# A change to a kernel

A Trainium2 kernel in Tile. Each change is traced through the code before it is run; then its result is given, and at the end why.

## The inputs

From the reference program:

~~~python
D_MODEL = 1024
BATCH = 1
SEQ = 512
DEPTH = 1
CTX_LEN = 256
GRID_W = 64
D_MIX = D_MODEL
GLA_WIDTH = D_MIX // 2
GLA_HEADS = 4
GLA_DK = 64
GLA_DV = GLA_WIDTH // GLA_HEADS
GLA_QK = GLA_HEADS * GLA_DK
GLA_RANK = 16
GLA_GATE_NORM = 16.0
GLA_CHUNK = 64
S5_WIDTH = D_MIX - GLA_WIDTH
S5_CH = 16
S5_GROUPS = S5_WIDTH // S5_CH
S5_STATE = 64
N_EXPERTS = 32
TOP_K = 4
D_FF = D_MODEL
SWIGLU_ALPHA = 1.702
SWIGLU_LIMIT = 7.0
MOE_BLOCK = 128
EPS = 1e-6
IN_SPLITS = (GLA_QK, 2 * GLA_QK, 2 * GLA_QK + GLA_WIDTH, 2 * GLA_QK + 2 * GLA_WIDTH,
             2 * GLA_QK + 2 * GLA_WIDTH + 2 * GLA_RANK)
IN_COLS = IN_SPLITS[-1] + S5_WIDTH
kernel_name = "hybrid_gla_s5_moe_prefix_dit"
_first_inputs = setup_inputs
_narrow_inputs = setup_inputs
~~~

The reference program's inputs, by name, type and shape:

~~~text
x: float32 [1, 512, 1024]
c: float32 [1, 1024]
ctx: float32 [1, 256, 1024]
c_ctx: float32 [1024]
ada_w: float32 [1, 1024, 6144]
ada_b: float32 [1, 6144]
norm_mix_w: float32 [1, 1024]
w_in: float32 [1, 1024, 2080]
gla_lr_up: float32 [1, 2, 16, 256]
gla_lr_bias: float32 [1, 2, 256]
gla_norm_w: float32 [1, 128]
s5_lam_re: float32 [1, 2, 32, 64]
s5_lam_im: float32 [1, 2, 32, 64]
s5_log_dt: float32 [1, 2, 32]
s5_b_re: float32 [1, 2, 32, 64, 16]
s5_b_im: float32 [1, 2, 32, 64, 16]
s5_c_re: float32 [1, 2, 32, 16, 64]
s5_c_im: float32 [1, 2, 32, 16, 64]
s5_d: float32 [1, 512]
glu_w: float32 [1, 512, 512]
glu_b: float32 [1, 512]
w_out: float32 [1, 1024, 1024]
norm_ffn_w: float32 [1, 1024]
router_w: float32 [1, 1024, 32]
router_b: float32 [1, 32]
exp_w_gu: float32 [1, 32, 1024, 2048]
exp_b_gu: float32 [1, 32, 2048]
exp_w_down: float32 [1, 32, 1024, 1024]
exp_b_down: float32 [1, 32, 1024]
final_norm_w: float32 [1024]
~~~

## The kernel

This version passes the check below. Parts that the changes do not touch are left out, as marked.

~~~python
import math
from contextlib import ExitStack
import numpy as np
import concourse.bass as bass
import concourse.tile as tile
from concourse import mybir
from concourse._compat import with_exitstack
F32 = mybir.dt.float32
F32R = mybir.dt.float32r
BF = mybir.dt.bfloat16
I32 = mybir.dt.int32
I16 = mybir.dt.int16
U32 = mybir.dt.uint32
AF = mybir.ActivationFunctionType
OP = mybir.AluOpType
AX = mybir.AxisListType
PSUM = bass.MemoryType.PSUM
D = 1024
L = 512
LC = 256
P = 128
KT = D // P
EPS = 1e-6
PI = math.pi
C1 = 6.28125
C2 = 0.0019350051879882812
C3 = 2 * PI - C1 - C2
MAGIC = 1.5 * 2.0 ** 23
PLACES = 13
ORDER = (12, 2, 6, 0, 1, 4, 7, 5, 3, 9, 8, 10, 11)
NSLOT2 = 2
# ... lines 32 to 42 stand in the diff
def hybrid_layer_kernel(ctx, tc, I, out, tap=None, stage=99):
    nc = tc.nc
    if tap is None:
        tap = lambda *a: None
    keep_ = ctx.enter_context(tc.tile_pool(name="keep", bufs=1))
    S = ctx.enter_context(tc.tile_pool(name="slots", bufs=1))
    dram = ctx.enter_context(tc.tile_pool(name="dram", bufs=1, space=bass.MemoryType.DRAM))
    H = ctx.enter_context(tc.tile_pool(name="halves", bufs=1))
    pro = ExitStack()
    psum = pro.enter_context(tc.tile_pool(name="psum", bufs=1, space=PSUM))
    consts = pro.enter_context(tc.tile_pool(name="consts", bufs=1))
    W = pro.enter_context(tc.tile_pool(name="whalves", bufs=1))
    small = pro.enter_context(tc.tile_pool(name="small", bufs=2))
    V = nc.vector
    def place(n, name, shape=(P, 2048), dt=F32):
        return S.tile(list(shape), dt, name=name, tag=f"n{n}")
    def half(n, name, shape=(P, 1024), dt=F32):
        return H.tile(list(shape), dt, name=name, tag=f"h{n}")
    def whalf(name, shape=(P, 1024), dt=F32, n=None):
        if n is None:
            return W.tile(list(shape), dt, name=name, tag="w", bufs=HALVES["w"])
        return W.tile(list(shape), dt, name=name, tag=f"w{n}")
    def work(name, shape=(P, 512), dt=F32):
        return small.tile(list(shape), dt, name=name, tag="t2k", bufs=4)
    def bank(name):
        return psum.tile([P, 512], F32, name=name, tag="b", bufs=6)
    sides_ = [0]
    def side(name, n=None):
        if n is None:
            sides_[0] ^= 1
            n = sides_[0]
        return psum.tile([P, 512], F32, name=name, tag=f"c{n}")
    ident = keep_.tile([P, P], F32, name="ident")
# ... lines 76 to 82 left out
    V.tensor_reduce(eye16, ident.rearrange("p (g c) -> p c g", c=16), AX.X, OP.add)
    restart = consts.tile([P, 512], F32, name="restart")
    nc.gpsimd.memset(restart, 1.0)
    nc.gpsimd.memset(restart.rearrange("p (c t) -> p c t", t=P)[:, :, 0:1], 0.0)
    keep = consts.tile([P, 2, P], I32, name="keep")
    for z in range(2):
        V.tensor_scalar(keep[:, z], io, 0.0, None, OP.is_gt if z == 0 else OP.is_lt)
    def transpose(ps, src, k=P):
        nc.tensor.transpose(ps, src, ident[:k, :k])
# ... lines 92 to 103 stand in the diff
    nc.scalar.dma_start(rows[32:40], I["norm_mix_w"].rearrange("o (r p) -> (o r) p", p=P))
    lamr = consts.tile([64, 64], F32, name="lamr")
# ... lines 106 to 129 stand in the diff
    xc = [xcs[:, 4 * j:4 * j + 4] for j in range(2)]
    win = I["w_in"][0].rearrange("(k p) n -> p k n", p=P)
    def load(name, src):
        ws = []
        for j in range(src.shape[1] // 2):
            w = whalf(f"{name}_w{j}", (P, 2, 512))
            nc.sync.dma_start(w, src[:, 2 * j:2 * j + 2])
            ws.append(w)
# ... lines 138 to 204 stand in the diff
            def col(c0):
# ... lines 206 to 270 stand in the diff
        eng.tensor_tensor(tmp, a[1], b[1], op=OP.mult)
        eng.tensor_tensor(o[0], o[0], tmp, op=OP.subtract)
# ... lines 273 to 285 stand in the diff
            transpose(pb[:, c * 32:(c + 1) * 32], bv[:, c], 32)
# ... lines 287 to 294 stand in the diff
            a = a[:, :, ::-1]
        if channel_first:
            return a.rearrange("p g (o k) -> p g o k", o=1).to_broadcast([P, n, 16, 8])
        return a.rearrange("p g (k o) -> p g k o", o=1).to_broadcast([P, n, 8, 16])
    def over_powers(m, d, channel_first, g0=0, n=16):
        a = m[:, d * 16 + g0:d * 16 + g0 + n]
        if channel_first:
            return a.rearrange("p g (c o) -> p g c o", o=1).to_broadcast([P, n, 16, 8])
        return a.rearrange("p g (o c) -> p g o c", o=1).to_broadcast([P, n, 8, 16])
    wt = {}
    def chunk_weights(d):
        pr_, pi_ = powers(0, d, d == 1, 0, True), powers(1, d, d == 1, 0, True)
# ... lines 307 to 312 stand in the diff
                t = work("wtmp", (P, 4, 16, 8))
# ... lines 314 to 337 stand in the diff
        for j in range(2):
            cl.append([place(3 + 4 * j + r, f"cl{j}{r}", (P, 2, 8, 8, 16)) for r in range(2)])
            for d in range(2):
                g0 = j * 8
                c0, c1 = over_powers(cc_[0], d, False, g0, 8), over_powers(cc_[1], d, False, g0, 8)
                pr0, pi0 = powers(0, d, d == 0, 1, False, g0, 8), powers(1, d, d == 0, 1, False, g0, 8)
                for o, a, b, op in ((cl[j][0][:, d], pr0, pi0, (0, 1)), (cl[j][1][:, d], pr0, pi0, (1, 0))):
                    m0, m1 = ((c0, pr0), (c1, pi0)) if op[0] == 0 else ((c1, pr0), (c0, pi0))
                    for g in range(0, 8, 4):
                        gs = slice(g, g + 4)
                        cd = work("wtmp", (P, 4, 8, 16))
                        V.tensor_tensor(o[:, gs], m0[0][:, gs], m0[1][:, gs], op=OP.mult)
                        V.tensor_tensor(cd, m1[0][:, gs], m1[1][:, gs], op=OP.mult)
                        V.tensor_tensor(o[:, gs], o[:, gs], cd, op=OP.add if op[0] == 0 else OP.subtract)
    def lags():
        for j in range(2):
            lag = work("lag", (P, 2, 15, 16))
            pl = side("plag")
            for ti in range(2):
                def out_(q):
                    return pl[32 * q:32 * q + 32, ti * 240:(ti + 1) * 240], ti * 4 + q, j * 8 + ti * 4 + q
                for d in range(2):
                    for r in range(2):
                        for q in range(4):
                            o, gl_, gp = out_(q)
                            w8 = cl[j][r][:, d, gl_].rearrange("p k c -> p (k c)")
                            src = w8[:, 0:112] if d == 0 else w8[:, 16:128]
                            dst = o[:, 128:240] if d == 0 else o[:, 0:112]
                            nc.tensor.matmul(dst, bd[r][:, d * 16 + gp], src, start=(r == 0), stop=(r == 1),
                                             skip_group_check=True)
# ... lines 368 to 373 left out
            nc.scalar.activation(lag.rearrange("p t k c -> p (t k c)"), pl[:, :480], AF.Copy)
            for ti in range(2):
                t = j * 2 + ti
                V.scalar_tensor_tensor(lag[:, ti, 7], eye16, cols[:, 40 + t:41 + t], lag[:, ti, 7], op0=OP.mult, op1=OP.add)
            nc.sync.dma_start(ld[j * 256:(j + 1) * 256].rearrange("(t q) k -> q t k", q=P), lag.rearrange("p t k c -> p t (k c)"))
    def distances(j):
        TZ.append(place(9 + j, f"TZ{j}", (P, 16, P)))
        tz = TZ[j].rearrange("(c s) g n -> s c g n", s=8)
        for s_ in range(8):
# ... lines 383 to 432 stand in the diff
        return xcs[:, k, lo:lo + n]
    def unit(w, h, o, opens, lhs, rhs):
        for kk in range(2):
            k = 2 * h + kk
            nc.tensor.matmul(o, lhs(k, w[:, kk]), rhs(k, w[:, kk]), start=opens and k == 0, stop=k == KT - 1,
                             skip_group_check=True)
    def project(name, c0, outs, also=None):
        for h in range(4):
            w = wcols(name, c0, h)[0]
# ... lines 442 to 448 left out
        return wk
    pu = [bank(f"pu{t}") for t in range(4)]
    puc = [bank(f"puc{t}") for t in range(2)]
    outs = []
# ... lines 453 to 495 stand in the diff
    udc = dram.tile([512, LC], F32, name="udc")
    with tc.high_priority():
      for t in range(4):
        uT = work("uT")
# ... lines 500 to 510 stand in the diff
        nc.sync.dma_start(U[j][:, :, 64:96], udc[f].rearrange("(g c) (s w) -> (c s) g w", c=16, s=8))
    tap("U0", U[0])
    XV = keep_.tile([P, 16, 2, 2, 65], F32, name="XV", tag="xv")
    vt = []
    def chunk_inputs(h):
# ... lines 516 to 522 stand in the diff
                for r in range(2):
                    for g2 in range(2):
                        nc.tensor.matmul(pv[g2 * 64:(g2 + 1) * 64, (d * 2 + r) * 96:(d * 2 + r + 1) * 96],
                                         wt[d][r][:, gp, g2 * 64:(g2 + 1) * 64], U[g2][:, gp, :],
                                         start=True, stop=True)
            pvv = pv[:, :384].rearrange("p (d r w) -> p d r w", d=2, r=2)
            nc.scalar.activation(bass.AP(tensor=XV.tensor, offset=XV.offset + gp * 260 + 1,
                                         ap=[list(XV.ap[0]), [129, 2], [65, 2], [1, 64]]), pvv[..., 0:64], AF.Copy)
# ... lines 531 to 570 left out
    nc.scalar.activation(kc2, kc2, AF.Exp, scale=1.0 / 16)
    qd, kd = {}, {}
    sc = consts.tile([P, 2, 2, 4, 3], F32, name="sc")
    for z in range(2):
# ... lines 575 to 577 left out
        cv = cum.rearrange("p h (c t) -> p h c t", t=P)
        mid, last = (63, 127) if z == 0 else (64, 0)
# ... lines 580 to 588 left out
        nc.scalar.activation(kd[z], cum, AF.Exp, scale=-1.0 / 16)
    se = consts.tile([P, 2, 2, 4, 3], F32, name="se")
    nc.scalar.activation(se, sc, AF.Exp, scale=1.0 / 16)
    outs = []
    for t in range(4):
        outs.append((pk[t], True, colsl(t), lambda k, wk: hlat(k)))
        if t >= 2:
# ... lines 596 to 602 stand in the diff
        nc.scalar.activation(kT[:, t], pk[2 + t], AF.Copy)
    nc.scalar.activation(kcT.rearrange("p h t -> p (h t)"), pkc, AF.Copy)
    nc.sync.dma_start(gq[:, 0:2], qT)
    nc.sync.dma_start(gq[:, 2:4], kT)
    for z in range(2):
        V.tensor_tensor(kc2[:, z], kc2[:, z], kcT, op=OP.mult)
    for z in range(2):
        qdl = V.tensor_tensor(qd[z], qd[z], qT, op=OP.mult)
        kdl = V.tensor_tensor(kd[z], kd[z], kT, op=OP.mult)
    def pairs(n, d, g0, ng):
        w, m = 16 >> n, 1 << n
        cv = vt[d][:, g0:g0 + ng].rearrange("p g r (c b) -> p g r c b", b=2 * m)
# ... lines 615 to 617 left out
        V.tensor_tensor(ta, first, re, op=OP.mult)
        V.tensor_tensor(tb, first[:, :, ::-1], im, op=OP.mult)
        V.tensor_tensor(second, second, ta, op=OP.add)
        V.tensor_tensor(second, second, tb, op=OP.add)
# ... lines 622 to 633 left out
    def spread(d, g0, ng, first, step, swap=False):
# ... lines 635 to 643 left out
        V.tensor_tensor(ta, spread(d, 0, 16, src, step), re, op=OP.mult)
        V.tensor_tensor(tb, spread(d, 0, 16, src, step, True), im, op=OP.mult)
        V.tensor_tensor(to, to, ta, op=OP.add)
        return V.tensor_tensor(to, to, tb, op=OP.add)
# ... lines 648 to 653 left out
        src, dst = xv(n, 64 - n), xv(n + 8, 56 - n)
        sa = small.tile([P, 16, 2, 2], F32, name="sa")
        sb = small.tile([P, 16, 2, 2], F32, name="sb")
        V.tensor_tensor(sa, src, lr64, op=OP.mult)
        V.tensor_tensor(sb, src[:, :, :, ::-1], lx64, op=OP.mult)
        V.tensor_tensor(sa, sa, sb, op=OP.add)
        V.tensor_tensor(dst, sa, dst, op=OP.add)
# ... lines 661 to 668 left out
    outs = []
    for t in range(6):
        outs.append((pv[t], True, (lambda k, wk, t=t: hlat(k, t * P, P) if t < 4 else hctx(k, (t - 4) * P, P)), weights))
# ... lines 672 to 695 left out
        pb = bank("pkt")
# ... lines 697 to 739 left out
    bias = bias_parts(tc, dram, I, whalf, work)
# ... lines 741 to 790 left out
        sq_, rs = head_norm(ov)
# ... lines 792 to 836 left out
    ordered.enter_context(tc.manual_schedule(engines={mybir.EngineType.SP}))
# ... lines 838 to 882 left out
    R = route_constants(tc, mt, io, ident)
# ... lines 884 to 902 left out
        sq = work("sq2", (P, 512), BF)
# ... lines 904 to 906 left out
        pb = bank("pgl")
# ... lines 908 to 929 left out
        nc.scalar.activation(z_, pz, AF.Sigmoid, bias=cols[:, 48 + b:49 + b])
        V.tensor_tensor(s5T[:, b], z_, yg[:, b], op=OP.mult)
    ordered.close()
    h2d = dram.tile([L, D], F32, name="h2d")
    acc = dram.tile([L, D], F32, name="acc")
    for t in range(4):
        nc.sync.dma_start(x1[t], I["x"][0, t * P:(t + 1) * P])
    A2, B2 = half(4, "A2"), half(5, "B2")
    brow_(B2, 1)
    brow_(A2, 2)
# ... lines 940 to 949 stand in the diff
    lg = R["lg"]
    def marks_():
        return small.tile([P, NE, 4], F32, name="oh", bufs=1)
    nt = [{} for t in range(4)]
    def begun(t):
        nt[t]["m0"] = small.tile([P, 1], F32, name=f"m0{t}", bufs=1)
        V.tensor_scalar(nt[t]["m0"], ss2[t][:, 0:1], 1.0 / D, EPS, OP.mult, OP.add)
    def stat(t):
        ms, rt = [small.tile([P, 1], F32, name=name) for name in ("ms", "rt")]
# ... lines 959 to 961 left out
    def norm(t):
        ms, rt = nt[t]["root"]
        r0, e = [small.tile([P, 1], F32, name=name) for name in ("r0", "e")]
        V.reciprocal(r0, rt)
        V.scalar_tensor_tensor(e, r0, ms, r0, op0=OP.mult, op1=OP.mult)
        V.tensor_scalar(e, e, -0.5, 1.5, OP.mult, OP.add)
        nt[t]["rs"] = small.tile([P, 1], F32, name="rs")
        V.tensor_tensor(nt[t]["rs"], r0, e, op=OP.mult)
# ... lines 970 to 1000 left out
    ordered.enter_context(tc.manual_schedule(engines={getattr(mybir.EngineType, o) for o in ORD}))
# ... lines 1002 to 1057 left out
NE = 32
# ... lines 1059 to 1063 left out
def route_constants(tc, mt, io, ident):
    nc = tc.nc
    V = nc.vector
    at = [0]
# ... lines 1068 to 1082 left out
    R = {}
# ... lines 1084 to 1114 left out
    V.scalar_tensor_tensor(qcol, mul, float(L), qcol, op0=OP.mult, op1=OP.add)
# ... lines 1116 to 1145 left out
    V = tc.nc.vector
# ... lines 1147 to 1152 left out
    V.tensor_copy(R["mb"][:, t], R["mask"][:, t])
def places(tc, R, bank):
    nc = tc.nc
    V = nc.vector
    mb, mask, one, posm = [R[k] for k in ("mb", "mask", "one", "posm")]
# ... lines 1158 to 1171 left out
    V = nc.vector
# ... lines 1173 to 1177 left out
    V.tensor_tensor(e4, e4, es.to_broadcast([P, 4, 4]), op=OP.mult)
# ... lines 1179 to 1188 left out
def moe_phase(ctx, tc, I, out, place, half, dram, transpose, R, x1, h2d, acc, modd):
    nc = tc.nc
    V = nc.vector
    psum = ctx.enter_context(tc.tile_pool(name="psm", bufs=1, space=PSUM))
    def bank(tag, bufs=1):
        return psum.tile([P, 512], F32, name=tag, tag=tag, bufs=bufs)
    rest = bank("rest")
    mc = ctx.enter_context(tc.tile_pool(name="mc", bufs=1))
    cnt, cnti, posm, tv, iot, pid, ie = [R[k] for k in ("cnt", "cnti", "posm", "tv", "iot", "pid", "ie")]
    qcol, emod, mul, bparts, eqe, uno, tok = [R[k] for k in ("qcol", "emod", "mul", "bparts", "eqe", "uno", "tok")]
    mw = ctx.enter_context(tc.tile_pool(name="mw", bufs=2))
    S2 = ctx.enter_context(tc.tile_pool(name="slots2", bufs=NSLOT2))
    turns = [0]
    def ring(name, shape=(P, 2048), dt=F32, at=None):
# ... lines 1203 to 1208 left out
        return S2.tile(list(shape), dt, name=name, tag="s")
# ... lines 1210 to 1250 left out
    def table(pm, tve, early=False):
# ... lines 1252 to 1261 left out
        a = mw.tile([P, 2], F32, name="a_")
# ... lines 1263 to 1272 left out
        V.tensor_tensor(a, tk, mul, op=OP.mult)
# ... lines 1274 to 1282 left out
        for s, (src, n, c0, c1) in enumerate(((h22, 2 * L, 0, 512), (h24, 4 * L, 512, 768))):
# ... lines 1284 to 1290 left out
    def turn(name, src, paired=False):
        blocks = src.rearrange("p (m r j) -> p m j r", r=P, j=2) if paired else src.rearrange("p (m j r) -> p m j r", r=P, j=2)
        o = mw.tile([P, 6, P], F32, name=name, bufs=1)
        for c0, c1 in ((0, 4), (4, 6)):
            pb = bank("turn", 2)
            for i in range(c0, c1):
                transpose(pb[:, (i - c0) * P:(i - c0 + 1) * P], blocks[:, i // 2, i % 2])
            nc.scalar.activation(o[:, c0:c1].rearrange("p b r -> p (b r)"), pb[:, :(c1 - c0) * P], AF.Copy)
        return o
# ... lines 1300 to 1327 left out
        sg = mw.tile([P, 256], F32, name="sgm")
        V.tensor_scalar(at, pg[:, 0:256], 7.0, None, OP.min)
        nc.scalar.activation(sg, at, AF.Sigmoid, scale=1.702)
        V.tensor_scalar(li, pg[:, 256:512], 7.0, -7.0, OP.min, OP.max)
        V.scalar_tensor_tensor(at, li, 1.0, at, op0=OP.add, op1=OP.mult)
        V.tensor_tensor(at, at, sg, op=OP.mult)
# ... lines 1334 to 1361 left out
        ps = slice(p * 64, (p + 1) * 64)
# ... lines 1363 to 1379 left out
        for s, (dst, n, src) in enumerate(((acc2, 2 * L, y), (acc4, 4 * L, yr))):
# ... lines 1381 to 1383 left out
    def add(i, ps, first, second, start=True):
        t, q = divmod(i, 2)
        ts = slice(t * P, (t + 1) * P)
# ... lines 1387 to 1391 left out
    def up(xT, gu, e96, when=None, between={}, pieces=1):
        on_pe = when(nc.tensor) if when else None
        at = mw.tile([P, 768], F32, name="at", bufs=1)
# ... lines 1395 to 1419 left out
        xn = gather(1, tabs[1][0])
    xT = turn("xT", x0_)
# ... lines 1422 to 1439 left out
        V.tensor_tensor(cme, cme, more, op=OP.mult)
# ... lines 1441 to 1451 left out
    ordered.enter_context(tc.manual_schedule(engines={mybir.EngineType.PE}))
# ... lines 1453 to 1471 left out
        at = up(xT, gus.pop(e), e96s[e], when(e), between, PIECES[min(e, 2)])
# ... lines 1473 to 1487 left out
    ss = mc.tile([P, 4, 2], F32, name="ssf")
# ... lines 1489 to 1498 left out
    ordered.enter_context(tc.manual_schedule(engines={getattr(mybir.EngineType, o) for o in ("PE", "DVE", "Activation")}))
# ... lines 1500 to 1505 left out
        ps = bank(tags[i], 2 if tags[i][0] == "t" else 1)
# ... lines 1507 to 1527 left out
            pm = mw.tile([P, 4, 1], F32, name="pm", bufs=1)
# ... lines 1529 to 1549 left out
    rs = rstd(nc, mc, st, D)
# ... lines 1551 to 1556 left out
def rstd(nc, pool, ss, n):
    return rstd_inv(nc, pool, *rstd_root(nc, pool, ss, n))
def rstd_root(nc, pool, ss, n):
    w = ss.shape[1]
    ms = pool.tile([P, w], F32, name="ms")
# ... lines 1562 to 1570 left out
    nc.vector.tensor_tensor(e, r0, ms, op=OP.mult)
    nc.vector.tensor_tensor(e, e, r0, op=OP.mult)
    nc.vector.tensor_scalar(e, e, -0.5, 1.5, OP.mult, OP.add)
    rs = pool.tile([P, w], F32, name="rs")
    nc.vector.tensor_tensor(rs, r0, e, op=OP.mult)
# ... lines 1576 to 1594 left out
~~~

## The check

Each version is built for the chip and then run in the instruction-level simulator with its race detector on. The run must end, and the outputs must be finite and agree with the reference within bounds. A version can fail by a data race, a semaphore race, a deadlock, NaN or inf, wrong values, a read of memory that it has not written, or a refusal by the build. The simulator fills memory that was never written with NaN and refuses most reads of bytes that still belong to an earlier tile. Tile gives a tile its slot at its first write; tiles of one tag take their slots in the order in which the code first writes them, while other ready work may be reordered; a deadlock over slots is found when the kernel is built.

## Change 1, to the kernel above

~~~diff
--- before.py
+++ after.py
@@ -32,11 +32,10 @@
 NHALF = 6
 HALVES = {"w": 3}
 STEEP = 640.0
-AFTER = (1, 2, 3, 4)
-LOW0 = 7
-LOW1 = 17
-COND0 = 9
-COND = 2
+ADA1 = (7, 8, 9, 10)
+LOW = 20
+COND0 = 12
+CHUNK0 = 14
 def raw(t, offset, dims):
     return bass.AP(tensor=t.tensor, offset=t.offset + offset, ap=[list(d) for d in dims])
 @with_exitstack
@@ -92,12 +91,6 @@
     NR, NR2 = 40, 12
     rows = consts.tile([NR, P], F32, name="rows")
     rows2 = consts.tile([NR2, P], F32, name="rows2")
-    xt = []
-    for i in range(6):
-        t = half(i, f"xt{i}")
-        src = I["x"][0, i * P:(i + 1) * P] if i < 4 else I["ctx"][0, (i - 4) * P:(i - 3) * P]
-        nc.sync.dma_start(t, src)
-        xt.append(t)
     nc.scalar.dma_start(rows[0:8], I["c"].rearrange("o (r p) -> (o r) p", p=P))
     nc.scalar.dma_start(rows[8:16], I["c_ctx"].rearrange("(r p) -> r p", p=P))
     nc.scalar.dma_start(rows[16:32], I["ada_b"][:, 0:2 * D].rearrange("o (r p) -> (o r) p", p=P))
@@ -106,24 +99,10 @@
     lami = consts.tile([64, 64], F32, name="lami")
     ldt = consts.tile([64, 1], F32, name="ldt")
     nc.gpsimd.dma_start(ldt, I["s5_log_dt"].rearrange("o d (g a) -> (o d g) a", a=1))
+    nc.gpsimd.dma_start(lamr, I["s5_lam_re"].rearrange("o d g p -> (o d g) p"))
     nc.gpsimd.dma_start(lami, I["s5_lam_im"].rearrange("o d g p -> (o d g) p"))
-    nc.gpsimd.dma_start(lamr, I["s5_lam_re"].rearrange("o d g p -> (o d g) p"))
-    for g2 in range(2):
-        nc.gpsimd.dma_start(rows2[0:4].rearrange("t (q g c) -> t g q c", q=4, g=2)[:, g2],
-                            I["s5_d"][0, g2 * 256:(g2 + 1) * 256].rearrange("(t q c) -> t q c", t=4, q=4))
-    nc.gpsimd.dma_start(rows2[4:8], I["gla_lr_bias"].rearrange("o z (r p) -> (o z r) p", p=P))
-    nc.gpsimd.dma_start(rows2[8:12], I["glu_b"].rearrange("o (r p) -> (o r) p", p=P))
     brows = keep_.tile([32, 2, 2048], F32, name="brows", tag="xv")
-    for r, bn in enumerate(("s5_b_re", "s5_b_im")):
-        for d in range(2):
-            nc.scalar.dma_start(brows[d * 16:(d + 1) * 16, r].rearrange("q (h n) -> q h n", h=2),
-                                I[bn][0, d].rearrange("(h q) p c -> q h (p c)", h=2))
-    crow = [place(11 + r, f"crow{r}", (32, 16, 2, 64)) for r in range(2)]
-    def output_rows():
-        for r, cn in enumerate(("s5_c_re", "s5_c_im")):
-            for d in range(2):
-                for g2 in range(2):
-                    nc.sync.dma_start(crow[r][d * 16:(d + 1) * 16, :, g2], I[cn][0, d, g2 * 16:(g2 + 1) * 16])
+    crow = [place(11 + r, f"crow{r}", (32, 2, 16, 64)) for r in range(2)]
     t32s = whalf("t32s", (64, 16, 64))
     xn = [place(j, f"xn{j}", (P, 4, L)) for j in range(2)]
     xcs = place(2, "xc", (P, KT, LC))
@@ -138,67 +117,120 @@
         return ws
     def wcols(name, c0, h):
         return load(f"{name}{h}", win[:, 2 * h:2 * h + 2, c0:c0 + 512])
+    xt = [half(i, f"xt{i}") for i in range(6)]
     adac = [[], []]
     ahead = {}
-    for p in range(2):
+    def conditioning(p):
         for k in range(KT):
             if k % 2 == 0:
                 t = place(3 + 4 * p + k // 2, f"ada{p}{k}", (P, 2, 2, 512))
             nc.sync.dma_start(t[:, k % 2], I["ada_w"][0, k * P:(k + 1) * P, 0:2 * D].rearrange("p (c n) -> p c n", c=2)[:, :, p * 512:(p + 1) * 512])
             adac[p].append(t[:, k % 2])
-        if p == 0:
-            for h in range(2):
-                ahead["wu", h] = wcols("wu", 1568, h)
-    output_rows()
+    gnw = consts.tile([P, P], F32, name="gnw")
+    rwt = small.tile([P, KT, 32], F32, name="rwt", bufs=1)
+    rbb = small.tile([P, 32], F32, name="rbb", bufs=1)
+    def early_loads():
+     with tc.manual_schedule(engines={mybir.EngineType.SP}):
+        for i in range(4):
+            nc.sync.dma_start(xt[i], I["x"][0, i * P:(i + 1) * P])
+        conditioning(0)
+        ahead["wu", 0] = wcols("wu", 1568, 0)
+        for i in range(2):
+            nc.sync.dma_start(xt[4 + i], I["ctx"][0, i * P:(i + 1) * P])
+        for r, bn in enumerate(("s5_b_re", "s5_b_im")):
+            for d in range(2):
+                nc.sync.dma_start(brows[d * 16:(d + 1) * 16, r].rearrange("q (h n) -> q h n", h=2),
+                                  I[bn][0, d].rearrange("(h q) p c -> q h (p c)", h=2))
+        ahead["wu", 1] = wcols("wu", 1568, 1)
+        conditioning(1)
+        for r, cn in enumerate(("s5_c_re", "s5_c_im")):
+            for d in range(2):
+                nc.sync.dma_start(crow[r][d * 16:(d + 1) * 16].rearrange("q h c p -> q h (c p)"),
+                                  I[cn][0, d].rearrange("(h q) c p -> q h (c p)", h=2))
+        nc.sync.dma_start(gnw, raw(I["gla_norm_w"], 0, [[0, P], [1, P]]))
+        nc.sync.dma_start(rwt, I["router_w"][0].rearrange("(k p) e -> p k e", p=P))
+        nc.sync.dma_start(rbb, raw(I["router_b"], 0, [[0, P], [1, 32]]))
+    early_loads()
+    for g2 in range(2):
+        nc.gpsimd.dma_start(rows2[0:4].rearrange("t (q g c) -> t g q c", q=4, g=2)[:, g2],
+                            I["s5_d"][0, g2 * 256:(g2 + 1) * 256].rearrange("(t q c) -> t q c", t=4, q=4))
+    nc.gpsimd.dma_start(rows2[4:8], I["gla_lr_bias"].rearrange("o z (r p) -> (o z r) p", p=P))
+    nc.gpsimd.dma_start(rows2[8:12], I["glu_b"].rearrange("o (r p) -> (o r) p", p=P))
     pr = bank("ps_rows")
     transpose(pr[:, :NR], rows, NR)
     cols = consts.tile([P, NR + NR2], F32, name="cols")
     nc.vector.tensor_copy(cols[:, :NR], pr[:, :NR])
     sg = consts.tile([P, 16], F32, name="sg")
-    nc.scalar.activation(sg, cols[:, 0:16], AF.Sigmoid)
     stc = consts.tile([P, KT, 32], F32, name="stc")
-    nc.gpsimd.memset(stc, 0.0)
-    for j in range(2):
-        nc.vector.tensor_tensor(stc[:, :, j], cols[:, 8 * j:8 + 8 * j], sg[:, 8 * j:8 * j + 8], op=OP.mult)
-    for i in range(6):
-        t = xt[i]
+    V.memset(stc, 0.0)
+    def silu():
+        nc.scalar.activation(sg, cols[:, 0:16], AF.Exp, scale=-1.0)
+        V.tensor_scalar(sg, sg, 1.0, None, OP.add)
+        V.reciprocal(sg, sg)
+        for j in range(2):
+            V.tensor_tensor(stc[:, :, j], cols[:, 8 * j:8 + 8 * j], sg[:, 8 * j:8 * j + 8], op=OP.mult)
+    t32n = []
+    def t32(name, n=64):
+        t32n.append(name)
+        return t32s[:, len(t32n) - 1, :n]
+    dt = t32("dt", 1)
+    ea, ang, nn, sn, sh = t32("ea"), t32("ang"), t32("nn"), t32("sn"), t32("sh")
+    def decays():
+        nc.scalar.activation(dt, ldt, AF.Exp)
+        V.tensor_scalar(ea, lamr, dt, None, OP.mult)
+        V.tensor_scalar(ang, lami, dt, None, OP.mult)
+        nc.scalar.activation(ea, ea, AF.Exp)
+    def angles():
+        V.tensor_scalar(nn, ang, 1.0 / (2 * PI), MAGIC, OP.mult, OP.add)
+        V.tensor_scalar(nn, nn, MAGIC, None, OP.subtract)
+        for cc in (C1, C2, C3):
+            V.scalar_tensor_tensor(ang, nn, -cc, ang, op0=OP.mult, op1=OP.add)
+        V.tensor_scalar(ang, ang, 3.1415925, -3.1415925, OP.min, OP.max)
+        nc.scalar.activation(sn, ang, AF.Sin)
+        nc.scalar.activation(sh, ang, AF.Sin, scale=0.5)
+    def squares(i):
         sq = work("sq", (P, D), BF)
         ss = small.tile([P, 1], F32, name="ss")
-        nc.scalar.activation(sq, t, AF.Square, accum_out=ss)
-        rs = rstd(nc, small, ss, D)
-        nc.vector.tensor_scalar(t, t, rs, None, OP.mult)
+        nc.scalar.activation(sq, xt[i], AF.Square, accum_out=ss)
+        return ss
+    def scaled_tokens(i, ss):
+        V.tensor_scalar(xt[i], xt[i], rstd(nc, small, ss, D), None, OP.mult)
+    def turned_tokens(i):
+        t = xt[i]
         for hh in range(2):
-            pb = bank(f"xT{i}{hh}")
+            pb = bank(f"xT{i}{hh}") if i < 4 else side(f"xT{i}{hh}")
             for b in range(4):
                 transpose(pb[:, b * P:(b + 1) * P], t[:, (hh * 4 + b) * P:(hh * 4 + b + 1) * P])
-            if i < 4:
-                dst = xn[hh][:, :, i * P:(i + 1) * P]
+            dst = xn[hh][:, :, i * P:(i + 1) * P] if i < 4 else xc[hh][:, :, (i - 4) * P:(i - 3) * P]
+            src = pb.rearrange("p (b t) -> p b t", t=P)
+            if hh:
+                V.tensor_copy(dst, src)
             else:
-                dst = xc[hh][:, :, (i - 4) * P:(i - 3) * P]
-            nc.scalar.activation(dst, pb.rearrange("p (b t) -> p b t", t=P), AF.Copy)
-    gates_w = half(0, "gates_w", (P, 768))
-    lrs = gates_w[:, 0:256].rearrange("p (k r) -> p k r", k=KT)
-    nc.sync.dma_start(lrs, win[:, :, 1536:1568])
-    gw = gates_w[:, 256:768].rearrange("p (z n) -> p z n", z=2)
-    nc.gpsimd.memset(gw, 0.0)
-    gnw = consts.tile([P, P], F32, name="gnw")
-    nc.gpsimd.dma_start(gnw, raw(I["gla_norm_w"], 0, [[0, P], [1, P]]))
+                nc.scalar.activation(dst, src, AF.Copy)
     A1, B1, pa = [], [], []
     def shifts(p, k):
         if k == 0:
-            pa.append(side(f"ps_ada{p}", 0) if p else bank(f"ps_ada{p}"))
+            pa.append(side(f"ps_ada{p}", 0))
         for c in range(2):
             for hh in range(2):
                 q = 2 * c + hh
                 nc.tensor.matmul(pa[p][32 * q:32 * q + 32, :256], stc[:, k, :], adac[p][k][:, c, hh * 256:(hh + 1) * 256],
                                  start=(k == 0), stop=(k == KT - 1), skip_group_check=True)
     def columns(p):
+        eng = nc.gpsimd if p else V
         with tc.high_priority():
             mrow = work("mrow", (P, 256))
-            nc.vector.tensor_copy(mrow, pa[p][:, :256])
-            pm = side("ps_mod", 0) if p else bank("ps_mod")
+            if p:
+                nc.scalar.activation(mrow, pa[p][:, :256], AF.Copy)
+            else:
+                V.tensor_copy(mrow, pa[p][:, :256])
+            pm = side("ps_mod", 1)
             for b in range(2):
                 transpose(pm[:, b * P:(b + 1) * P], mrow[:, b * P:(b + 1) * P])
+            if p:
+                pms = consts.tile([P, 256], F32, name="pms")
+                nc.scalar.activation(pms, pm[:, :256], AF.Copy)
+                pm = pms
             pmv = pm[:, :256].rearrange("p (b c h j) -> p c h b j", b=2, c=2, h=2)
             A1.append(consts.tile([P, 2, 4], F32, name=f"A1{p}"))
             B1.append(consts.tile([P, 2, 4], F32, name=f"B1{p}"))
@@ -206,65 +238,19 @@
                 return cols[:, c0 + 4 * p:c0 + 4 * p + 4].rearrange("p (h b) -> p h b", h=2)
             for j in range(2):
                 a_, b_ = [o[p][:, j].rearrange("p (h b) -> p h b", h=2) for o in (A1, B1)]
-                nc.vector.scalar_tensor_tensor(a_, pmv[:, 1, :, :, j], 1.0, col(24), op0=OP.add, op1=OP.add)
-                nc.vector.tensor_tensor(a_, a_, col(32), op=OP.mult)
-                nc.vector.tensor_tensor(b_, pmv[:, 0, :, :, j], col(16), op=OP.add)
-    for k in range(KT):
-        shifts(0, k)
-    columns(0)
-    t32n = []
-    def t32(name, n=64):
-        t32n.append(name)
-        return t32s[:, len(t32n) - 1, :n]
-    pr2 = side("ps_pq", 1)
-    transpose(pr2[:, :NR2], rows2, NR2)
-    V.tensor_copy(cols[:, NR:], pr2[:, :NR2])
-    dt = t32("dt", 1)
-    nc.scalar.activation(dt, ldt, AF.Exp)
-    ea, ang, nn, sn, sh = t32("ea"), t32("ang"), t32("nn"), t32("sn"), t32("sh")
-    V.tensor_scalar(ea, lamr, dt, None, OP.mult)
-    V.tensor_scalar(ang, lami, dt, None, OP.mult)
-    nc.scalar.activation(ea, ea, AF.Exp)
-    V.tensor_scalar(nn, ang, 1.0 / (2 * PI), MAGIC, OP.mult, OP.add)
-    V.tensor_scalar(nn, nn, MAGIC, None, OP.subtract)
-    for cc in (C1, C2, C3):
-        V.scalar_tensor_tensor(ang, nn, -cc, ang, op0=OP.mult, op1=OP.add)
-    V.tensor_scalar(ang, ang, 3.1415925, -3.1415925, OP.min, OP.max)
-    nc.scalar.activation(sn, ang, AF.Sin)
-    nc.scalar.activation(sh, ang, AF.Sin, scale=0.5)
+                eng.tensor_tensor(a_, pmv[:, 1, :, :, j], one_more[:, p].rearrange("p (h b) -> p h b", h=2), op=OP.add)
+                eng.tensor_tensor(a_, a_, col(32), op=OP.mult)
+                eng.tensor_tensor(b_, pmv[:, 0, :, :, j], col(16), op=OP.add)
     lb = [t32("lbr"), t32("lbi")]
     ff = [t32("ffr"), t32("ffi")]
-    V.tensor_tensor(sh, sh, sh, op=OP.mult)
-    V.tensor_scalar(sh, sh, -2.0, 1.0, OP.mult, OP.add)
-    V.tensor_tensor(lb[0], ea, sh, op=OP.mult)
-    V.tensor_tensor(lb[1], ea, sn, op=OP.mult)
     den, t0 = t32("den"), t32("t0")
-    V.tensor_tensor(den, lamr, lamr, op=OP.mult)
-    V.tensor_tensor(t0, lami, lami, op=OP.mult)
-    V.tensor_tensor(den, den, t0, op=OP.add)
-    V.reciprocal(den, den)
-    V.tensor_scalar(nn, lb[0], -1.0, None, OP.add)
-    V.tensor_tensor(ff[0], nn, lamr, op=OP.mult)
-    V.tensor_tensor(t0, lb[1], lami, op=OP.mult)
-    V.tensor_tensor(ff[0], ff[0], t0, op=OP.add)
-    V.tensor_tensor(ff[0], ff[0], den, op=OP.mult)
-    V.tensor_tensor(ff[1], lb[1], lamr, op=OP.mult)
-    V.tensor_tensor(t0, nn, lami, op=OP.mult)
-    V.tensor_tensor(ff[1], ff[1], t0, op=OP.subtract)
-    V.tensor_tensor(ff[1], ff[1], den, op=OP.mult)
-    def pick(ps, src):
-        for g2 in range(2):
-            sel = ident[:64, :64].rearrange("k (d g n) -> k g d n", d=2, g=2)[:, g2]
-            nc.tensor.matmul(ps[g2 * 64:(g2 + 1) * 64], src, sel, start=True, stop=True, skip_group_check=True)
-    pq = side("ps_pq", 1)
-    for i, t in enumerate(lb + ff):
-        pick(pq[:, i * 32:(i + 1) * 32], t)
     pw = consts.tile([P, 2, 9, 32], F32, name="pw")
     fz = consts.tile([P, 2, 32], F32, name="fz")
     V.memset(pw[:, 0, 0], 1.0)
     V.memset(pw[:, 1, 0], 0.0)
-    V.tensor_copy(pw[:, :, 1], pq[:, 0:64].rearrange("p (r g) -> p r g", r=2))
-    V.tensor_copy(fz, pq[:, 64:128].rearrange("p (r g) -> p r g", r=2))
+    bb_ = [consts.tile([P, 32, 16], F32, name=f"bb{r}") for r in range(2)]
+    lv = consts.tile([P, 5, 2, 32], F32, name="lv")
+    lvx = consts.tile([P, 5, 2, 32], F32, name="lvx")
     ctmp = consts.tile([P, 512], F32, name="ctmp")
     def cmul(eng, o, a, b, tmp):
         eng.tensor_tensor(o[0], a[0], b[0], op=OP.mult)
@@ -273,13 +259,44 @@
         eng.tensor_tensor(o[1], a[0], b[1], op=OP.mult)
         eng.tensor_tensor(tmp, a[1], b[0], op=OP.mult)
         eng.tensor_tensor(o[1], o[1], tmp, op=OP.add)
-    for n in (1, 2, 4):
-        bb = [pw[:, r, n:n + 1].to_broadcast([P, n, 32]) for r in range(2)]
-        cmul(V, [pw[:, r, n + 1:2 * n + 1] for r in range(2)], [pw[:, r, 1:n + 1] for r in range(2)], bb,
-             ctmp[:, :n * 32].rearrange("p (k g) -> p k g", g=32))
-    bb_ = [consts.tile([P, 32, 16], F32, name=f"bb{r}") for r in range(2)]
+    def pick(ps, src):
+        for g2 in range(2):
+            sel = ident[:64, :64].rearrange("k (d g n) -> k g d n", d=2, g=2)[:, g2]
+            nc.tensor.matmul(ps[g2 * 64:(g2 + 1) * 64], src, sel, start=True, stop=True, skip_group_check=True)
     pb_ = []
-    for r in range(2):
+    def small_columns():
+        pr2 = side("ps_pq", 1)
+        transpose(pr2[:, :NR2], rows2, NR2)
+        V.tensor_copy(cols[:, NR:], pr2[:, :NR2])
+    def discretized():
+        V.tensor_tensor(sh, sh, sh, op=OP.mult)
+        V.tensor_scalar(sh, sh, -2.0, 1.0, OP.mult, OP.add)
+        V.tensor_tensor(lb[0], ea, sh, op=OP.mult)
+        V.tensor_tensor(lb[1], ea, sn, op=OP.mult)
+        V.tensor_tensor(den, lamr, lamr, op=OP.mult)
+        V.tensor_tensor(t0, lami, lami, op=OP.mult)
+        V.tensor_tensor(den, den, t0, op=OP.add)
+        V.reciprocal(den, den)
+        V.tensor_scalar(nn, lb[0], -1.0, None, OP.add)
+        V.tensor_tensor(ff[0], nn, lamr, op=OP.mult)
+        V.tensor_tensor(t0, lb[1], lami, op=OP.mult)
+        V.tensor_tensor(ff[0], ff[0], t0, op=OP.add)
+        V.tensor_tensor(ff[0], ff[0], den, op=OP.mult)
+        V.tensor_tensor(ff[1], lb[1], lamr, op=OP.mult)
+        V.tensor_tensor(t0, nn, lami, op=OP.mult)
+        V.tensor_tensor(ff[1], ff[1], t0, op=OP.subtract)
+        V.tensor_tensor(ff[1], ff[1], den, op=OP.mult)
+    def picked():
+        pq = side("ps_pq", 1)
+        for i, t in enumerate(lb + ff):
+            pick(pq[:, i * 32:(i + 1) * 32], t)
+        V.tensor_copy(pw[:, :, 1], pq[:, 0:64].rearrange("p (r g) -> p r g", r=2))
+        V.tensor_copy(fz, pq[:, 64:128].rearrange("p (r g) -> p r g", r=2))
+        for n in (1, 2, 4):
+            bb = [pw[:, r, n:n + 1].to_broadcast([P, n, 32]) for r in range(2)]
+            cmul(V, [pw[:, r, n + 1:2 * n + 1] for r in range(2)], [pw[:, r, 1:n + 1] for r in range(2)], bb,
+                 ctmp[:, :n * 32].rearrange("p (k g) -> p k g", g=32))
+    def input_rows(r):
         pb = side(f"ps_b{r}", 1)
         bv = brows[:, r].rearrange("q (s c) -> q c s", c=16)
         for c in range(16):
@@ -287,8 +304,16 @@
         bt = work("bt")
         nc.scalar.activation(bt, pb, AF.Copy)
         pb_.append(bt.rearrange("p (c g) -> p g c", g=32))
-    fb = [fz[:, r].rearrange("p (g o) -> p g o", o=1).to_broadcast([P, 32, 16]) for r in range(2)]
-    cmul(V, bb_, pb_, fb, ctmp.rearrange("p (g c) -> p g c", c=16))
+    def input_matrix():
+        fb = [fz[:, r].rearrange("p (g o) -> p g o", o=1).to_broadcast([P, 32, 16]) for r in range(2)]
+        cmul(V, bb_, pb_, fb, ctmp.rearrange("p (g c) -> p g c", c=16))
+    def long_decays():
+        V.tensor_copy(lv[:, 0].rearrange("p r (g d) -> p r g d", d=2), pw[:, :, 8].rearrange("p r (d g) -> p r g d", d=2))
+        for n in range(4):
+            a = [lv[:, n, r] for r in range(2)]
+            cmul(V, [lv[:, n + 1, r] for r in range(2)], a, a, ctmp[:, :32])
+        V.tensor_scalar(lvx[:, :, 0], lv[:, :, 1], -1.0, None, OP.mult)
+        V.tensor_copy(lvx[:, :, 1], lv[:, :, 1])
     def powers(r, d, rising, first, channel_first, g0=0, n=16):
         a = pw[:, r, first:first + 8, d * 16 + g0:d * 16 + g0 + n].rearrange("p k g -> p g k")
         if not rising:
@@ -307,6 +332,11 @@
         br_, bi_ = over_powers(bb_[0], d, True), over_powers(bb_[1], d, True)
         wr = [place(3 + 4 * d + r, f"w{'ri'[r]}{d}", (P, 16, 16, 8)) for r in range(2)]
         wt[d] = [place(5 + 4 * d + r, f"wt{d}{r}", (P, 16, P)) for r in range(2)]
+        def turn(r, g):
+            pb = side("ps_w", 1)
+            for j in range(4):
+                transpose(pb[:, j * P:(j + 1) * P], wr[r][:, g + j].rearrange("p c k -> p (c k)"))
+            nc.scalar.activation(wt[d][r][:, g:g + 4].rearrange("p g s -> p (g s)"), pb, AF.Copy)
         for g in range(0, 16, 4):
             gs = slice(g, g + 4)
             for r, (o, a, b, op) in enumerate(((wr[0], pr_, pi_, OP.subtract), (wr[1], pi_, pr_, OP.add))):
@@ -314,24 +344,22 @@
                 V.tensor_tensor(o[:, gs], br_[:, gs], a[:, gs], op=OP.mult)
                 V.tensor_tensor(t, bi_[:, gs], b[:, gs], op=OP.mult)
                 V.tensor_tensor(o[:, gs], o[:, gs], t, op=op)
-                pb = side("ps_w", 1)
-                for j in range(4):
-                    transpose(pb[:, j * P:(j + 1) * P], o[:, g + j].rearrange("p c k -> p (c k)"))
-                nc.scalar.activation(wt[d][r][:, gs].rearrange("p g s -> p (g s)"), pb, AF.Copy)
+        return [(turn, r, g) for g in range(0, 16, 4) for r in range(2)]
     cc_ = [consts.tile([P, 32, 16], F32, name=f"cc{r}") for r in range(2)]
     def output_columns():
         for r in range(2):
             pb = side(f"ps_c{r}", 1)
-            cv = crow[r].rearrange("q c g p -> q c (g p)")
             for c in range(16):
-                transpose(pb[:, c * 32:(c + 1) * 32], cv[:, c], 32)
+                for h in range(2):
+                    nc.tensor.matmul(pb[h * 64:(h + 1) * 64, c * 32:(c + 1) * 32], crow[r][:, h, c], ident[:32, :32],
+                                     start=True, stop=True, skip_group_check=True)
             nc.scalar.activation(cc_[r], pb.rearrange("p (c g) -> p g c", g=32), AF.Copy, scale=-1.0 if r else 1.0)
     cl, TZ, bd = [], [], []
     ld = dram.tile([512, 240], F32, name="ld")
     def output_weights():
         for r in range(2):
             bd.append(whalf(f"bd{r}", (P, 32, 32), n=3 + r))
-            nc.gpsimd.memset(bd[r], 0.0)
+            V.memset(bd[r], 0.0)
             for g2 in range(2):
                 hs = slice(g2 * 64, (g2 + 1) * 64)
                 nc.scalar.activation(bd[r][hs, :, g2 * 16:(g2 + 1) * 16], bb_[r][hs], AF.Copy)
@@ -383,50 +411,53 @@
             nc.sync.dma_start(tz[s_], ld[j * 256:(j + 1) * 256, (7 - s_) * 16:(15 - s_) * 16].rearrange("(g c) w -> c g w", c=16))
     modd = dram.tile([8, 512], F32, name="modd")
     def condition():
-        ring = keep_.tile([P, 2, 2048], F32, name="adb2", tag="xv")
+        ring = keep_.tile([P, 4, 1024], F32, name="adb2", tag="xv")
+        mob = whalf("mob", (P, 2, 512), n=5)
         def step(g, k):
             if k == 0:
                 pa2.append(side(f"pa2{g}", 0))
-            t = ring[:, k % 2]
-            nc.sync.dma_start(t, I["ada_w"][0, k * P:(k + 1) * P, 2048 + g * 2048:4096 + g * 2048])
+            n = (g * KT + k) % 4
+            if n < 2:
+                ts = [ring[:, 2 * n + i] for i in range(2)]
+            else:
+                ts = [half(2 * n - 2 + i, "adb3") for i in range(2)]
+            for i, t in enumerate(ts):
+                c = 2048 + g * 2048 + i * 1024
+                nc.sync.dma_start(t, I["ada_w"][0, k * P:(k + 1) * P, c:c + 1024])
             for q in range(4):
-                nc.tensor.matmul(pa2[g][32 * q:32 * q + 32, :], stc[:, k, :], t[:, q * 512:(q + 1) * 512],
+                nc.tensor.matmul(pa2[g][32 * q:32 * q + 32, :], stc[:, k, :], ts[q // 2][:, q % 2 * 512:q % 2 * 512 + 512],
                                  start=(k == 0), stop=(k == KT - 1), skip_group_check=True)
             if k == KT - 1:
-                with tc.high_priority():
-                    o, b = work("mo"), work("mb")
-                    nc.gpsimd.memset(b, 0.0)
-                    nc.sync.dma_start(b[::32], I["ada_b"][0, 2048 + g * 2048:4096 + g * 2048].rearrange("(q n) -> q n", q=4))
-                    V.tensor_tensor(o, b, pa2[g], op=OP.add)
-                    nc.sync.dma_start(modd[g * 4:g * 4 + 4], o[::32])
+                nc.scalar.activation(mob[:, g], pa2[g], AF.Copy)
+        def finish():
+            for g in range(2):
+                b = work("mb")
+                nc.gpsimd.memset(b, 0.0)
+                nc.sync.dma_start(b[::32], I["ada_b"][0, 2048 + g * 2048:4096 + g * 2048].rearrange("(q n) -> q n", q=4))
+                V.tensor_tensor(mob[:, g], mob[:, g], b, op=OP.add)
+                nc.sync.dma_start(modd[g * 4:g * 4 + 4], mob[::32, g])
         pa2 = []
-        return step
+        return step, finish
     lrT = half(1, "lrT", (P, L + LC))
     def sides(p):
         return (0, L, xn[p]), (1, LC, xc[p])
-    def modulate(p):
+    def modulate(p, ms=(0, 1)):
         with tc.high_priority():
             for kk in range(4):
-                for m, n, src in sides(p):
-                    h, a, b = src[:, kk], A1[p][:, m, kk:kk + 1], B1[p][:, m, kk:kk + 1]
-                    if (kk + m) % 2:
-                        last = nc.scalar.activation(h, h, AF.Identity, bias=b, scale=a)
+                for m in ms:
+                    h, a, b = sides(p)[m][2][:, kk], A1[p][:, m, kk:kk + 1], B1[p][:, m, kk:kk + 1]
+                    if p or kk % 2:
+                        nc.scalar.activation(h, h, AF.Identity, bias=b, scale=a)
                     else:
                         V.tensor_scalar(h, h, a, b, OP.mult, OP.add)
-        return last
-    def low_rank(p):
-        for m, n, src in sides(p):
+    def low_rank():
+        for m, n, src in ((0, L, xn), (1, LC, xc)):
             pl = side("pl", 1)
-            for kk in range(4):
-                nc.tensor.matmul(pl[32 * kk:32 * kk + 32, :n], lrs[:, 4 * p + kk], src[:, kk], start=True, stop=True,
+            for k in range(KT):
+                kk = k % 4
+                nc.tensor.matmul(pl[32 * kk:32 * kk + 32, :n], lrs[:, k], src[k // 4][:, kk], start=k < 4, stop=k >= 4,
                                  skip_group_check=True)
-            o = lrT[:, m * L:m * L + n]
-            with tc.high_priority():
-                if p == 0:
-                    nc.scalar.activation(o, pl[:, :n], AF.Copy)
-                else:
-                    V.tensor_tensor(o, o, pl[:, :n], op=OP.add)
-    modulate(0)
+            nc.scalar.activation(lrT[:, m * L:m * L + n], pl[:, :n], AF.Copy)
     def hlat(k, lo=0, n=L):
         return xn[k // 4][:, k % 4, lo:lo + n]
     def hctx(k, lo=0, n=LC):
@@ -453,43 +484,81 @@
     for t in range(4):
         outs.append((pu[t], True, colsl(t), lambda k, wk: hlat(k)))
         outs.append((puc[t // 2][:, (t % 2) * LC:(t % 2 + 1) * LC], t % 2 == 0, colsl(t), lambda k, wk: hctx(k)))
-    ahead["wu", 2] = wcols("wu", 1568, 2)
-    cond = condition()
+    cond, cond_end = condition()
     todo_c = [(g, k) for g in range(2) for k in range(KT)]
-    with tc.manual_schedule(engines={mybir.EngineType.PE}):
-        late = list(range(4, KT))
-        for k in range(4):
-            shifts(1, k)
-        for i, (h, o) in enumerate([(h, o) for h in range(4) for o in outs]):
-            if i == LOW0:
-                low_rank(0)
+    one_more = consts.tile([P, 2, 4], F32, name="one_more")
+    with tc.manual_schedule(engines={mybir.EngineType.PE, mybir.EngineType.Activation}):
+        ss = [squares(i) for i in range(2)]
+        transpose(pr[:, :NR], rows, NR)
+        V.tensor_copy(cols[:, :NR], pr[:, :NR])
+        silu()
+        V.tensor_scalar(one_more.rearrange("p a b -> p (a b)"), cols[:, 24:32], 1.0, None, OP.add)
+        decays()
+        scaled_tokens(0, ss[0])
+        scaled_tokens(1, ss[1])
+        turned_tokens(0)
+        ss.append(squares(2))
+        turned_tokens(1)
+        shifts(0, 0)
+        scaled_tokens(2, ss[2])
+        ss.append(squares(3))
+        turned_tokens(2)
+        shifts(0, 1)
+        shifts(0, 2)
+        scaled_tokens(3, ss[3])
+        turned_tokens(3)
+        for k in range(3, KT):
+            shifts(0, k)
+        angles()
+        discretized()
+        columns(0)
+        modulate(0, (0,))
+        w = [ahead["wu", h][0] for h in range(2)]
+        unit(w[0], 0, *outs[0])
+        small_columns()
+        unit(w[0], 0, *outs[2])
+        picked()
+        ss += [squares(i) for i in range(4, 6)]
+        for i in range(4, 6):
+            scaled_tokens(i, ss[i])
+        unit(w[0], 0, *outs[4])
+        input_rows(0)
+        turned_tokens(4)
+        unit(w[0], 0, *outs[6])
+        input_rows(1)
+        input_matrix()
+        turned_tokens(5)
+        modulate(0, (1,))
+        gates_w = half(0, "gates_w", (P, 768))
+        lrs = gates_w[:, 0:256].rearrange("p (k r) -> p k r", k=KT)
+        gw = gates_w[:, 256:768].rearrange("p (z n) -> p z n", z=2)
+        V.memset(gw, 0.0)
+        nc.sync.dma_start(lrs, win[:, :, 1536:1568])
+        for q in range(4):
+            for z in range(2):
+                nc.sync.dma_start(gw[q * 32 + z * 16:q * 32 + (z + 1) * 16, z], I["gla_lr_up"][0, z])
+        turns = chunk_weights(0)
+        late = list(range(KT))
+        ahead["wu", 2] = wcols("wu", 1568, 2)
+        for i, (h, o) in list(enumerate([(h, o) for h in range(4) for o in (outs if h else outs[0::2] + outs[1::2])]))[4:]:
+            if i == 8:
                 ahead["wu", 3] = wcols("wu", 1568, 3)
-            if i == LOW1:
-                low_rank(1)
             unit(ahead["wu", h][0], h, *o)
-            if i >= COND0 and (i - COND0) % COND == 0:
-                cond(*todo_c.pop(0))
-            if late and i in AFTER:
-                shifts(1, late.pop(0))
+            if i in ADA1:
+                for k in range(2):
+                    shifts(1, late.pop(0))
                 if not late:
                     columns(1)
-                    last = modulate(1)
-    with tc.issue_after(last.ins):
-        chunk_weights(0)
-        chunk_weights(1)
-        output_columns()
-        output_weights()
-    for q in range(4):
-        for z in range(2):
-            nc.sync.dma_start(gw[q * 32 + z * 16:q * 32 + (z + 1) * 16, z], I["gla_lr_up"][0, z])
-    lv = consts.tile([P, 5, 2, 32], F32, name="lv")
-    V.tensor_copy(lv[:, 0].rearrange("p r (g d) -> p r g d", d=2), pw[:, :, 8].rearrange("p r (d g) -> p r g d", d=2))
-    for n in range(4):
-        a = [lv[:, n, r] for r in range(2)]
-        cmul(V, [lv[:, n + 1, r] for r in range(2)], a, a, ctmp[:, :32])
-    lvx = consts.tile([P, 5, 2, 32], F32, name="lvx")
-    V.tensor_scalar(lvx[:, :, 0], lv[:, :, 1], -1.0, None, OP.mult)
-    V.tensor_copy(lvx[:, :, 1], lv[:, :, 1])
+                    modulate(1)
+                    turns += chunk_weights(1)
+                    long_decays()
+            if i == LOW:
+                low_rank()
+            if i >= COND0 and todo_c:
+                cond(*todo_c.pop(0))
+            if i >= CHUNK0 and turns:
+                f, *a = turns.pop(0)
+                f(*a)
     Us = [place(11 + j, f"U{j}") for j in range(2)]
     U = [t[:, 0:1536].rearrange("p (g w) -> p g w", w=96) for t in Us]
     ud = dram.tile([512, L], F32, name="ud")
@@ -500,11 +569,16 @@
         nc.scalar.activation(uT, pu[t], AF.Copy)
         nc.sync.dma_start(ud[t * P:(t + 1) * P], uT)
         uTc = work("uTc", (P, 8, 32))
-        V.tensor_copy(uTc.rearrange("p s c -> p c s"),
-                      puc[t // 2][:, (t % 2) * LC:(t % 2 + 1) * LC].rearrange("p (c s) -> p c s", s=8))
+        nc.scalar.activation(uTc.rearrange("p s c -> p c s"),
+                             puc[t // 2][:, (t % 2) * LC:(t % 2 + 1) * LC].rearrange("p (c s) -> p c s", s=8), AF.Copy)
         nc.sync.dma_start(udc[t * P:(t + 1) * P], uTc.rearrange("p s c -> p (s c)"))
+    for f, *a in turns:
+        f(*a)
+    output_columns()
+    output_weights()
     for g, k in todo_c:
         cond(g, k)
+    cond_end()
     for j in range(2):
         f = slice(j * 256, (j + 1) * 256)
         nc.sync.dma_start(U[j][:, :, 0:64], ud[f].rearrange("(g c) (s w) -> (c s) g w", c=16, s=8))
@@ -516,7 +590,7 @@
         if h:
             return
         for d in range(2):
-            vt.append(whalf(f"vt{d}", (P, 16, 2, 32), n=None if d else 5))
+            vt.append(whalf(f"vt{d}", (P, 16, 2, 32), n=5 - d))
         for gp in range(16):
             pv = bank("pv") if gp % 3 == 2 else side("pv")
             for d in range(2):
@@ -596,7 +670,8 @@
             outs.append((pkc[:, (t - 2) * LC:(t - 1) * LC], t == 2, colsl(t), lambda k, wk: hctx(k)))
     lags()
     project("wqk", 0, outs, chunk_inputs)
-    qT, kT = whalf("qT", (P, 2, L)), whalf("kT", (P, 2, L))
+    qk = place(10, "qk", (P, 4, L))
+    qT, kT = qk[:, 0:2], qk[:, 2:4]
     kcT = work("kcT", (P, 2, LC))
     for t in range(2):
         nc.scalar.activation(qT[:, t], pk[t], AF.Copy, scale=0.125)
@@ -940,10 +1015,6 @@
     nfw = whalf("nfw", n=4)
     nc.gpsimd.dma_start(nfw, raw(I["norm_ffn_w"], 0, [[0, P], [1, D]]))
     V.scalar_tensor_tensor(A2, A2, 1.0, nfw, op0=OP.add, op1=OP.mult)
-    rwt = small.tile([P, KT, 32], F32, name="rwt", bufs=1)
-    nc.gpsimd.dma_start(rwt, I["router_w"][0].rearrange("(k p) e -> p k e", p=P))
-    rbb = small.tile([P, 32], F32, name="rbb", bufs=1)
-    nc.gpsimd.dma_start(rbb, raw(I["router_b"], 0, [[0, P], [1, 32]]))
     w1 = [out_weights(1, part) for part in range(2)]
     for t in range(4):
         mixed(0, t, mix(0, t, w01, 1, pm0[t]))
~~~

### Trace

**Step 1. The hunks in order.**
- Constants: `AFTER/LOW0/LOW1/COND*` become `ADA1`, `LOW`, `COND0`, `CHUNK0`.
- Loads: x, ctx, `brows`, `crow`, ada_w, `gnw`, `rwt`, `rbb` move into `early_loads` under a manual SP order. `crow` becomes (32, 2, 16, 64).
- SiLU goes through Exp. The prologue is cut into functions.
- `columns`: new `pms` and `one_more`; GpSimd is used for p=1. xT of i≥4 goes to `side`.
- `chunk_weights` returns deferred turns. `output_columns` uses matmuls.
- `condition`: ring (P,4,1024) plus halves h2..h5, and `mob` on w5.
- `low_rank` is merged. The main PE and Activation section is rewritten.
- `uTc` goes to ScalarE. `vt` takes tags w5 and w4. `qk` takes n10. The late `rwt/rbb` loads are removed.

**Step 2. Early loads.** The SP order is xt0-3, ada p=0 (n3..n6), wu0, xt4-5, brows, wu1, ada p=1 (n7..n10), crow (n11, n12), then small ones. Can a fixed SP order block on a slot? Each is the first tenant of its slot. Tag "w" has 3 slots: wu0, wu1, then `t32s`, first written by the Exp into `dt`. All three fit, so nothing in this list waits for a release.

**Step 3. Tag "w" afterwards.** wu2 needs one release: `t32s` is last read by `picked()`, which is emitted before wu2. wu3 is emitted at i=8, and wu0 is last read at i=7. h=2 begins at i=16 and h=3 at i=24. No cycle forms.

**Step 4. Duplicate `pr` work.** `transpose(pr[:, :NR], rows, NR)` and its copy to `cols` now occur twice. The second writes the same values, and Tile orders the WAR and WAW accesses. `pr` frees its bank after the second copy. Redundant only.

**Step 5. PSUM tag "b", 6 slots.** First writes: pr, xT00..xT31, then pu0..pu3, then puc0, puc1. The `bank("pu…")` calls come before, but slots are given at first write. Every xT bank is drained by ScalarE (hh=0) or VectorE (hh=1). With pr and the xTs released, six tenants fit six slots.

**Step 6. Accumulation.** For h=0 the order is `outs[0::2] + outs[1::2]`, and `[4:]` skips the four pu units issued by hand as outs 0, 2, 4, 6. At i=4, outs[1] opens puc0 with start at k=0; at i=5, outs[3] has opens False. Does it add onto stale data? As the Trainium skill's PSUM page states, the start clears the bank's bits and a later matmul without it overwrites where the bit is clear. outs[1] only set bits in columns 0..255, so columns 256..511 are overwritten. puc1 at i=6, 7 is alike. For h≥1 the units accumulate and k=7 stops.

**Step 7. Tags c0 and c1, one bank each.** c0: pa0 (read by mrow0), xT41, xT51, pa1 (i=7..10), pa2[0] (i=12..19), pa2[1] (i=20..27). c1: pm, pr2, pq, ps_b0, xT40, ps_b1, xT50, pm again, then ps_w and pl. The bare `side` toggles 1,0,1,0 for xT40, 41, 50, 51. Could the fixed ScalarE order block a drain? Each drain stands in program order right after its producers and before the next tenant's matmul, so PE and ScalarE advance together.

**Step 8. Token statistics.** `ss` has 2 slots. squares 0,1; scaled 0,1; squares 2; scaled 2 precedes squares 3; squares 4,5; scaled 4,5. At most two are live. `sq` in t2k is write-only. bt0 and bt1 hold two of four t2k slots until `input_matrix`.

**Step 9. SiLU and modulation.** `Exp(-x)`, +1, reciprocal gives sigmoid. `one_more[:, p]` is 1+cols[24+4p..], matching the old expression's `1.0` plus col(24). For p=1 GpSimd reads `pms`, an SBUF copy, so no PSUM operand reaches it. For p=0 VectorE has one PSUM tensor input. `pmv`'s (b c h j) with j=32 fits 256 columns.

**Step 10. Readiness of xn and xc.** xn[0] is modulated before the first unit; xc[0] by `modulate(0,(1,))` before i=4. `ADA1` has four places times two shifts = 8, so `columns(1)` and `modulate(1)` run at i=10; k≥4 is first read at i=16. `low_rank` at i=20 reads both halves after that.

**Step 11. low_rank.** k=0..3 start quadrants 0..3; k=4..7 add in the same quadrants. A start clears only its own quadrant's bits, so k=1 does not disturb k=0. The sum matches the former ScalarE copy plus VectorE add. lrs and gw sit in h0, taken after xt0's readers; `V.memset(gw)` precedes the gw DMAs over the same bytes.

**Step 12. Chunk weights.** wr0 is n3,n4 after shifts(0); wt0 n5,n6; wr1 n7,n8 and wt1 n9,n10 after shifts(1). The turn count is 8+8=16, and i=14..31 offers 18 places. Each `turn` closes over its own call's `d` and `wr`. cl takes n3,n4,n7,n8 only after every turn.

**Step 13. Condition.** 16 steps run at i=12..27. n=0,1 use ring[:, 0..3]; n=2 uses h2,h3; n=3 uses h4,h5, all freed by turned tokens. q=3 reads ts[1][:, 512:1024], source column 3·512. brows was read by `input_rows` before the ring's first write. `mob` is copied at k=7, and `cond_end` adds the bias and stores rows 0, 32, 64, 96. vt0 takes w5 later.

**Step 14. output_columns.** lhsT crow[r][:, h, c] is [32,64], rhs ident[:32,:32], output [64,32] at partitions 64h: the old transpose's (g2 p) layout. Starts clear bits only, and nothing accumulates, so written data stays. U takes n11,n12 afterwards.

**Step 15. Late tags.** vt1 takes w4 after bd1; `lags()` reads bd before project's chunk_inputs writes vt1. qk takes n10 after wt1[1], read in chunk_inputs. Could TZ1 be live in n10 first? The calls of `distances` are in left-out lines; nothing printed between the lags and qk calls it. Later users of w4 are left out too.

**Step 16. Space.** The new tiles are pms (1 KiB) and one_more (32 B); rwt and rbb were already in `small`. The total cannot be formed.

**Step 17. Weighing.** No fault follows from printed lines. The riskiest new access is qk sharing n10 with wt1[1] and TZ1; the order `project("wqk", …, chunk_inputs)` before `qk = place(10, …)` closes the first half. The forecast is that the version passes, with remaining risk in unseen tenants of n10 and w4.

Verdict before the run: it passes the check (chance of passing: 83 in 100).

### Result

The version passed the check.

## Why change 1 passed

A near version deadlocked:

~~~text
DeadlockException: Deadlock detected!
Tile xt0_111 (needed by I-124, InstDMACopy from kernel.py::138) is waiting for a slot of tag 'h0' of pool 'halves' (bufs=1); all of that tag's slots are held by gates_w_117.
If the tiles on a line above must be live at the same time, raise bufs= for their tag or give some of them another tag.
  line 1662, in kernel: with tile.TileContext(nc, schedule_with_timeline_sim=True) as tc:
~~~

From that version to this one:

~~~diff
--- before.py
+++ after.py
@@ -127,7 +127,4 @@
             nc.sync.dma_start(t[:, k % 2], I["ada_w"][0, k * P:(k + 1) * P, 0:2 * D].rearrange("p (c n) -> p c n", c=2)[:, :, p * 512:(p + 1) * 512])
             adac[p].append(t[:, k % 2])
-    gates_w = half(0, "gates_w", (P, 768))
-    lrs = gates_w[:, 0:256].rearrange("p (k r) -> p k r", k=KT)
-    gw = gates_w[:, 256:768].rearrange("p (z n) -> p z n", z=2)
     gnw = consts.tile([P, P], F32, name="gnw")
     rwt = small.tile([P, KT, 32], F32, name="rwt", bufs=1)
@@ -151,12 +148,7 @@
                 nc.sync.dma_start(crow[r][d * 16:(d + 1) * 16].rearrange("q h c p -> q h (c p)"),
                                   I[cn][0, d].rearrange("(h q) c p -> q h (c p)", h=2))
-        nc.sync.dma_start(lrs, win[:, :, 1536:1568])
-        for q in range(4):
-            for z in range(2):
-                nc.sync.dma_start(gw[q * 32 + z * 16:q * 32 + (z + 1) * 16, z], I["gla_lr_up"][0, z])
         nc.sync.dma_start(gnw, raw(I["gla_norm_w"], 0, [[0, P], [1, P]]))
         nc.sync.dma_start(rwt, I["router_w"][0].rearrange("(k p) e -> p k e", p=P))
         nc.sync.dma_start(rbb, raw(I["router_b"], 0, [[0, P], [1, 32]]))
-    V.memset(gw, 0.0)
     early_loads()
     for g2 in range(2):
@@ -538,4 +530,12 @@
         turned_tokens(5)
         modulate(0, (1,))
+        gates_w = half(0, "gates_w", (P, 768))
+        lrs = gates_w[:, 0:256].rearrange("p (k r) -> p k r", k=KT)
+        gw = gates_w[:, 256:768].rearrange("p (z n) -> p z n", z=2)
+        V.memset(gw, 0.0)
+        nc.sync.dma_start(lrs, win[:, :, 1536:1568])
+        for q in range(4):
+            for z in range(2):
+                nc.sync.dma_start(gw[q * 32 + z * 16:q * 32 + (z + 1) * 16, z], I["gla_lr_up"][0, z])
         turns = chunk_weights(0)
         late = list(range(KT))
~~~

The slot that the near version broke is `h0`: the pool has `bufs=1`, and both `xt[0]` (`half(0, …)`) and `gates_w = half(0, "gates_w", (P, 768))` carry that tag. Tile gives a slot at first write, so the order of the first writes decides who waits.

In this version `xt[0]` is first written by the x load in `early_loads()`. Its readers, `squares(0)`, `scaled_tokens(0, ss[0])` and `turned_tokens(0)`, are all written before `V.memset(gw, 0.0)`, which now follows `modulate(0, (1,))`. None of these readers waits for `gates_w`, so the slot is released and `gates_w` then takes it.

The near version wrote `V.memset(gw, 0.0)` before `early_loads()`. That made `gates_w_117` the first tenant, and the message names it as holder while `xt0_111`, needed by the DMA I-124, waits. `gates_w` can be released only after its readers, and one of them is `low_rank()`. It reads `xn`, which is filled from `xt[0]`, so the wait closes on itself.

The holder and the waiter come from the message, and the first-write rule from the stated check. The circle through `low_rank()` is read from the code.

On a chip. No chip run of this version is shown, and a pass in the simulator leaves that open.

The trace in hindsight. The forecast was right. Step 11 decided it: `gates_w` in h0 is "taken after xt0's readers". Step 2 supports it, since the x loads are first tenants, but it did not name the rival for `h0`.

Step 16 is false: "The new tiles are pms (1 KiB) and one_more (32 B)". `mob`, `adb3` and `qk` are new as well. They reuse the existing tags w5, h2 to h5 and n10, at 4, 4 and 8 KiB, so they add no tag.

Steps 15 and 16 rested on left-out lines: the `distances` calls, later users of w4, and the space total. The pass settles that n10 and w4 raise no fault in the simulator and that the build finds space. It does not show where those lines stand.

To carry over. When loads are hoisted and a tile shares a one-slot tag, find every tile's first write, a memset included, and check that no reader or writer of the earlier tenant waits, directly or through other work, for the later one. A `tile()` call placed early is harmless; an early memset takes the slot.
